# Value-projection prologue: PE warm-up matmuls and the evacuation of the normalisation factor

A Trainium2 kernel in Tile, reviewed for correctness before it was run.

## The reference

~~~python
import jax, jax.numpy as jnp
from jax import lax
import numpy as np
D_MODEL = 1024
BATCH = 1
SEQ = 128
DEPTH = 2
DEC_BATCH = 1
DEC_SEQ = 256
PAST_LEN = 128
GRID_W = 64
N_MIXERS = 2
N_ATTN_LAYERS = (DEPTH + 1) // 2
N_GMLP_LAYERS = DEPTH // 2
N_HEADS = 16
HEAD_DIM = D_MODEL // N_HEADS
NA_ROWS = 8
NA_COLS = 16
Q_BLOCK = 128
CHUNK = 128
GMLP_WIDTH = 2 * D_MODEL
GMLP_GROUPS = 16
GMLP_GROUP_DIM = GMLP_WIDTH // GMLP_GROUPS
FFN_DIM = 2816
CONV_W = 3
EPS = 1e-6
kernel_name = 'hybrid_natten_gmlp_diffusion_step'
def rmsnorm(x, g):
    xf = x.astype(jnp.float32)
    y = xf * lax.rsqrt(jnp.mean(xf * xf, axis=-1, keepdims=True) + EPS)
    return (y * g.astype(jnp.float32)).astype(x.dtype)
def layernorm(x, g):
    xf = x.astype(jnp.float32)
    xc = xf - jnp.mean(xf, axis=-1, keepdims=True)
    y = xc * lax.rsqrt(jnp.mean(xc * xc, axis=-1, keepdims=True) + EPS)
    return (y * g.astype(jnp.float32)).astype(x.dtype)
def adaln(cond, w_ada, b_ada):
    mod = jax.nn.silu(cond) @ w_ada + b_ada
    return jnp.split(mod[:, None, :], 6, axis=-1)
def modulate(h, shift, scale):
    return h * (1 + scale) + shift
def qkv_proj(h, w_qkv):
    B, T, _ = h.shape
    qkv = (h @ w_qkv).reshape(B, T, 3, N_HEADS, HEAD_DIM)
    qkv = jnp.transpose(qkv, (2, 0, 3, 1, 4))
    return qkv[0], qkv[1], qkv[2]
def merge_heads(o):
    B, H, T, Dh = o.shape
    return jnp.transpose(o, (0, 2, 1, 3)).reshape(B, T, H * Dh)
def context_attention(q, k, v):
    B, H, S, Dh = q.shape
    nb = S // Q_BLOCK
    scale = HEAD_DIM ** -0.5
    qb = jnp.moveaxis(q.reshape(B, H, nb, Q_BLOCK, Dh), 2, 0)
    def block(qi):
        s = jnp.einsum('bhqd,bhkd->bhqk', qi, k).astype(jnp.float32) * scale
        p = jax.nn.softmax(s, axis=-1).astype(v.dtype)
        return jnp.einsum('bhqk,bhkd->bhqd', p, v)
    o = lax.map(block, qb)
    return jnp.moveaxis(o, 0, 2).reshape(B, H, S, Dh)
def neighbourhood_attention(q, k, v, k_ctx, v_ctx, rpb):
    B, H, T, Dh = q.shape
    rows = T // GRID_W
    kh = min(NA_ROWS, rows)
    n_win = kh * NA_COLS
    scale = HEAD_DIM ** -0.5
    qg = q.reshape(B, H, rows, GRID_W, Dh)
    kg = k.reshape(B, H, rows, GRID_W, Dh)
    vg = v.reshape(B, H, rows, GRID_W, Dh)
    r_idx = jnp.arange(rows)
    row_start = jnp.clip(r_idx - kh // 2, 0, rows - kh)
    cols = jnp.arange(GRID_W)
    col_start = jnp.clip(cols - NA_COLS // 2, 0, GRID_W - NA_COLS)
    col_idx = col_start[:, None] + jnp.arange(NA_COLS)[None, :]
    col_off = col_idx - cols[:, None] + (NA_COLS - 1)
    def row_block(args):
        q_r, r, rs = args
        k_blk = lax.dynamic_slice_in_dim(kg, rs, kh, axis=2)
        v_blk = lax.dynamic_slice_in_dim(vg, rs, kh, axis=2)
        k_win = k_blk[:, :, :, col_idx, :]
        v_win = v_blk[:, :, :, col_idx, :]
        row_off = rs + jnp.arange(kh) - r + (NA_ROWS - 1)
        bias = jnp.transpose(rpb[:, row_off][:, :, col_off], (0, 2, 1, 3))
        s_win = (jnp.einsum('bhqd,bhiqjd->bhqij', q_r, k_win).astype(jnp.float32) * scale
                 + bias.astype(jnp.float32)).reshape(B, H, GRID_W, n_win)
        s_ctx = jnp.einsum('bhqd,bhcd->bhqc', q_r, k_ctx).astype(jnp.float32) * scale
        p = jax.nn.softmax(jnp.concatenate([s_win, s_ctx], axis=-1), axis=-1).astype(v.dtype)
        p_win = p[..., :n_win].reshape(B, H, GRID_W, kh, NA_COLS)
        p_ctx = p[..., n_win:]
        return (jnp.einsum('bhqij,bhiqjd->bhqd', p_win, v_win)
                + jnp.einsum('bhqc,bhcd->bhqd', p_ctx, v_ctx))
    o = lax.map(row_block, (jnp.moveaxis(qg, 2, 0), r_idx, row_start))
    return jnp.moveaxis(o, 0, 2).reshape(B, H, T, Dh)
def chunk_gmlp(h, w_in, g_v, w_s, b_s, w_out):
    B, T, _ = h.shape
    nc = T // CHUNK
    z = jax.nn.gelu(h @ w_in)
    u, vv = jnp.split(z, 2, axis=-1)
    vv = layernorm(vv, g_v).reshape(B, nc, CHUNK, GMLP_GROUPS, GMLP_GROUP_DIM)
    mixed = jnp.einsum('gpq,bnqgc->bnpgc', w_s, vv) + jnp.transpose(b_s)[:, :, None]
    return (u * mixed.reshape(B, T, GMLP_WIDTH)) @ w_out
def conv_ffn(h, w_up, w_conv, b_conv, w_down):
    T = h.shape[1]
    a = h @ w_up
    pad = CONV_W // 2
    ap = jnp.pad(a, ((0, 0), (pad, pad), (0, 0)))
    a = sum(ap[:, j:j + T] * w_conv[j] for j in range(CONV_W)) + b_conv
    g, val = jnp.split(a, 2, axis=-1)
    return (jax.nn.silu(g) * val) @ w_down
def setup_inputs(seed: int = 0) -> dict:
    key = jax.random.key(seed)
    ks = jax.random.split(key, 24)
    D, E, F, G = D_MODEL, GMLP_WIDTH, FFN_DIM, GMLP_GROUPS
    nrm = jax.random.normal
    return {
        'x_prompt': nrm(ks[0], (BATCH, SEQ, D), jnp.float32),
        'x_sample': nrm(ks[1], (DEC_BATCH, DEC_SEQ, D), jnp.float32),
        'cache_k': nrm(ks[2], (DEC_BATCH, N_ATTN_LAYERS, N_HEADS, PAST_LEN, HEAD_DIM), jnp.float32),
        'cache_v': nrm(ks[3], (DEC_BATCH, N_ATTN_LAYERS, N_HEADS, PAST_LEN, HEAD_DIM), jnp.float32),
        'c': nrm(ks[4], (DEC_BATCH, D), jnp.float32),
        'c_ctx': nrm(ks[5], (D,), jnp.float32),
        'w_ada': nrm(ks[6], (DEPTH, D, 6 * D), jnp.float32) * D ** -0.5,
        'b_ada': nrm(ks[7], (DEPTH, 6 * D), jnp.float32) * 0.01,
        'norm_mix_g': 1.0 + 0.02 * nrm(ks[8], (DEPTH, D), jnp.float32),
        'norm_ffn_g': 1.0 + 0.02 * nrm(ks[9], (DEPTH, D), jnp.float32),
        'norm_final_g': 1.0 + 0.02 * nrm(ks[10], (D,), jnp.float32),
        'w_qkv': nrm(ks[11], (N_ATTN_LAYERS, D, 3 * D), jnp.float32) * D ** -0.5,
        'w_attn_out': nrm(ks[12], (N_ATTN_LAYERS, D, D), jnp.float32) * D ** -0.5,
        'rpb': 0.2 * nrm(ks[13], (N_ATTN_LAYERS, N_HEADS, 2 * NA_ROWS - 1, 2 * NA_COLS - 1), jnp.float32),
        'w_gmlp_in': nrm(ks[14], (N_GMLP_LAYERS, D, 2 * E), jnp.float32) * D ** -0.5,
        'g_gmlp_v': 1.0 + 0.02 * nrm(ks[15], (N_GMLP_LAYERS, E), jnp.float32),
        'w_spatial': nrm(ks[16], (N_GMLP_LAYERS, G, CHUNK, CHUNK), jnp.float32) * CHUNK ** -0.5,
        'b_spatial': 1.0 + 0.01 * nrm(ks[17], (N_GMLP_LAYERS, G, CHUNK), jnp.float32),
        'w_gmlp_out': nrm(ks[18], (N_GMLP_LAYERS, E, D), jnp.float32) * E ** -0.5,
        'w_ffn_up': nrm(ks[19], (DEPTH, D, 2 * F), jnp.float32) * D ** -0.5,
        'w_ffn_conv': nrm(ks[20], (DEPTH, CONV_W, 2 * F), jnp.float32) * CONV_W ** -0.5,
        'b_ffn_conv': 0.01 * nrm(ks[21], (DEPTH, 2 * F), jnp.float32),
        'w_ffn_down': nrm(ks[22], (DEPTH, F, D), jnp.float32) * F ** -0.5,
    }
def reference(x_prompt, x_sample, cache_k, cache_v, c, c_ctx, w_ada, b_ada, norm_mix_g,
              norm_ffn_g, norm_final_g, w_qkv, w_attn_out, rpb, w_gmlp_in, g_gmlp_v,
              w_spatial, b_spatial, w_gmlp_out, w_ffn_up, w_ffn_conv, b_ffn_conv, w_ffn_down):
    x = x_prompt
    ks_new, vs_new = [], []
    for l in range(DEPTH):
        sm, cm, gm, sf, cf, gf = adaln(c_ctx[None, :], w_ada[l], b_ada[l])
        h = modulate(rmsnorm(x, norm_mix_g[l]), sm, cm)
        j = l // N_MIXERS
        if l % N_MIXERS == 0:
            q, k, v = qkv_proj(h, w_qkv[j])
            mix = merge_heads(context_attention(q, k, v)) @ w_attn_out[j]
            ks_new.append(k)
            vs_new.append(v)
        else:
            mix = chunk_gmlp(h, w_gmlp_in[j], g_gmlp_v[j], w_spatial[j], b_spatial[j], w_gmlp_out[j])
        x = x + gm * mix
        h = modulate(rmsnorm(x, norm_ffn_g[l]), sf, cf)
        x = x + gf * conv_ffn(h, w_ffn_up[l], w_ffn_conv[l], b_ffn_conv[l], w_ffn_down[l])
    y_prompt = rmsnorm(x, norm_final_g)
    state_k = jnp.stack(ks_new, axis=1)
    state_v = jnp.stack(vs_new, axis=1)
    x = x_sample
    for l in range(DEPTH):
        sm, cm, gm, sf, cf, gf = adaln(c, w_ada[l], b_ada[l])
        h = modulate(rmsnorm(x, norm_mix_g[l]), sm, cm)
        j = l // N_MIXERS
        if l % N_MIXERS == 0:
            q, k, v = qkv_proj(h, w_qkv[j])
            o = neighbourhood_attention(q, k, v, cache_k[:, j], cache_v[:, j], rpb[j])
            mix = merge_heads(o) @ w_attn_out[j]
        else:
            mix = chunk_gmlp(h, w_gmlp_in[j], g_gmlp_v[j], w_spatial[j], b_spatial[j], w_gmlp_out[j])
        x = x + gm * mix
        h = modulate(rmsnorm(x, norm_ffn_g[l]), sf, cf)
        x = x + gf * conv_ffn(h, w_ffn_up[l], w_ffn_conv[l], b_ffn_conv[l], w_ffn_down[l])
    y_sample = rmsnorm(x, norm_final_g)
    return (y_prompt, y_sample, state_k, state_v)
_drawn_inputs = setup_inputs
def setup_inputs(seed=0):
    import zlib
    import numpy as np
    out = dict(_drawn_inputs(seed))
    spreads = {}
    factors = {'norm_mix_g': 3.261,
     'norm_ffn_g': 2.982,
     'norm_final_g': 24.02,
     'rpb': 22.872,
     'g_gmlp_v': 186.898,
     'b_spatial': 200.0,
     'b_ffn_conv': 7.213,
     'cache_k': 8.0,
     'cache_v': 8.0}
    for name, (base, spread) in spreads.items():
        noise = np.random.default_rng([zlib.crc32(name.encode()), seed]).standard_normal(out[name].shape)
        drawn = base * np.exp(spread * noise) if base else spread * noise
        out[name] = __import__('jax').numpy.asarray(drawn.astype(out[name].dtype))
    for name, factor in factors.items():
        out[name] = (out[name] * factor).astype(out[name].dtype)
    return out
~~~

## The kernel before

This version passed the check below.

~~~python
from contextlib import ExitStack
import concourse.bass as bass
import concourse.tile as tile
from concourse import mybir
from concourse.masks import make_identity
from concourse._compat import with_exitstack
F32 = mybir.dt.float32
F32R = mybir.dt.float32r
BF16 = mybir.dt.bfloat16
AF = mybir.ActivationFunctionType
ALU = mybir.AluOpType
AX = mybir.AxisListType
P = 128
D = 1024
KD = D // P
NPR = 128
NSA = 256
NT = NPR + NSA
GROUPS = ((0, 0, NPR), (1, NPR, NT))
HD = 64
NPAIR = 8
E2 = 2048
NG = 16
FF = 2816
KF = FF // P
EPS = 1e-6
NEG = -1e30
SM, CM, GM, SF, CF, GF = range(6)
O_MIXG, O_FFNG, O_FIN, O_GV, O_CW, O_CB = 0, 16, 32, 40, 56, 320
NPRM = 408
ADA_BUFS = 4
@with_exitstack
def backbone(ctx: ExitStack, tc: tile.TileContext, xT_in, cond_in, condr_in, b_ada_in, prm_in,
             ckT_in, cv_in, wsT_in, bs_in, rpb_in, w_ada, w_ada0, w_adaT, w_qk, w_v, w_o, w_gu, w_gv,
             w_gout, w_up, w_down, yT_out, skT_out, sv_out):
    nc = tc.nc
    PSUM = bass.MemoryType.PSUM
    cst = ctx.enter_context(tc.tile_pool(name="cst", bufs=1))
    stg = ctx.enter_context(tc.tile_pool(name="stg", bufs=3))
    whp = ctx.enter_context(tc.tile_pool(name="whp", bufs=5))
    wlp = ctx.enter_context(tc.tile_pool(name="wlp", bufs=5))
    adp = ctx.enter_context(tc.tile_pool(name="adp", bufs=ADA_BUFS))
    hp = ctx.enter_context(tc.tile_pool(name="hp", bufs=1))
    tmp = ctx.enter_context(tc.tile_pool(name="tmp", bufs=1))
    ps_mm = ctx.enter_context(tc.tile_pool(name="ps_mm", bufs=3, space=PSUM))
    ps_sc = ctx.enter_context(tc.tile_pool(name="ps_sc", bufs=2, space=PSUM))
    ps_ta = ctx.enter_context(tc.tile_pool(name="ps_ta", bufs=1, space=PSUM))
    ps_tb = ctx.enter_context(tc.tile_pool(name="ps_tb", bufs=1, space=PSUM))
    ps_ad = ctx.enter_context(tc.tile_pool(name="ps_ad", bufs=1, space=PSUM))
    def bank(pool):
        return pool.tile([P, 512], F32, name="bank", tag="bank")
    cond = cst.tile([P, KD, 2], F32, name="cond")
    nc.gpsimd.dma_start(cond, cond_in)
    xp = [cst.tile([P, 2, NT], F32, name=f"x{k}") for k in range(0, KD, 2)]
    x = [xp[k // 2][:, k % 2, :] for k in range(KD)]
    for k in range(KD // 2):
        nc.sync.dma_start(xp[k], xT_in[:, 2 * k:2 * k + 2, :])
    zero = cst.tile([P, 1], F32, name="zero")
    nc.vector.memset(zero, 0.0)
    nc.scalar.activation(zero, zero, AF.Silu)
    cond_s = cst.tile([P, KD, 32], F32, name="cond_s")
    nc.vector.memset(cond_s, 0.0)
    nc.scalar.activation(cond_s[:, :, 0:2], cond, AF.Silu)
    ident = cst.tile([P, P], F32, name="ident")
    make_identity(nc, ident)
    ones = cst.tile([P, P], F32, name="ones")
    nc.vector.memset(ones, 1.0)
    warm = bank(ps_ad)
    for _ in range(18):
        nc.tensor.matmul(warm[:, :P], ones, ones, start=True, stop=True)
    mhalf = cst.tile([P, 4], F32, name="mhalf")
    nc.vector.memset(mhalf, -0.5)
    def col(o):
        return prm[:, o:o + 1]
    def load(src, ahead=0):
        a, b = src.shape[1], src.shape[2]
        n = a * b
        st = stg.tile([P, 1024], F32, name="st", tag="st")
        hi = whp.tile([P, 1024], F32R, name="hi", tag="hi")
        nc.sync.dma_start(st[:, :n].rearrange("p (a b) -> p a b", b=b), src)
        lo = wlp.tile([P, 1024], F32R, name="lo", tag="lo")
        with tc.high_priority(ahead):
            nc.scalar.copy(hi[:, :n], st[:, :n])
            nc.vector.tensor_tensor(lo[:, :n], st[:, :n], hi[:, :n].bitcast(F32), ALU.subtract)
        return (hi[:, :n].rearrange("p (a b) -> p a b", b=b),
                lo[:, :n].rearrange("p (a b) -> p a b", b=b))
    def mac(out, a, b, start, stop):
        nc.tensor.matmul(out, a[0], b[0], start=start, stop=False)
        nc.tensor.matmul(out, a[0], b[1], start=False, stop=False)
        nc.tensor.matmul(out, a[1], b[0], start=False, stop=stop)
    def split(hi, lo, src):
        nc.scalar.copy(hi, src)
        nc.vector.tensor_tensor(lo, src, hi.bitcast(F32), ALU.subtract)
    mods = [cst.tile([P, 6, KD, 2], F32, name=f"mod{l}") for l in range(2)]
    def gain(l, pc, ks):
        g = (O_MIXG if pc == CM else O_FFNG) + 8 * l
        n = ks.stop - ks.start
        nc.vector.scalar_tensor_tensor(
            mods[l][:, pc, ks], mods[l][:, pc, ks], 1.0,
            prm[:, g + ks.start:g + ks.stop].unsqueeze(2).to_broadcast([P, n, 2]),
            ALU.add, ALU.mult)
    def ada_load(f, pool):
        w = []
        for hf in range(2):
            st = pool.tile([P, D], F32, name="adw", tag="adw")
            w.append(st.rearrange("p (a b) -> p a b", b=256))
            nc.sync.dma_start(w[hf], w_ada0[f, hf])
        return w
    w_first = ada_load(0, adp)
    b_ada = cst.tile([P, 2, 48], F32, name="b_ada")
    nc.sync.dma_start(b_ada, b_ada_in)
    prm = cst.tile([P, NPRM], F32, name="prm")
    nc.sync.dma_start(prm, prm_in)
    def ada_block(f, w, tpool=ps_tb):
        pa = bank(ps_ad)
        for kk in range(4):
            for hf in range(2):
                for q in range(2):
                    j = 2 * hf + q
                    tc.keep_in_program_order(
                        nc.tensor.matmul(pa[32 * j:32 * j + 32, 0:P], cond_s[:, 4 * hf + kk, :],
                                         w[hf][:, kk, P * q:P * q + P], start=(kk == 0),
                                         stop=(kk == 3), tile_position=(0, 32 * j)))
        sb = tmp.tile([P, 256], F32, name="ada_sb", tag="ada_sb")
        nc.scalar.copy(sb[:, :P], pa[:, :P])
        tp = bank(tpool)
        nc.tensor.transpose(tp[:, :P], sb[:, :P], ident)
        t = tp[:, :P].rearrange("p (h q r) -> p h q r", h=2, r=32)
        m = mods[0][:, 0:2, f]
        nc.vector.tensor_tensor(m, t[:, 0, :, 0:2],
                                b_ada[:, 0, 0:16].rearrange("p (q k) -> p q k", q=2)[:, :, f]
                                .unsqueeze(2).to_broadcast([P, 2, 2]), ALU.add)
        nc.vector.tensor_tensor(m, m, t[:, 1, :, 0:2], ALU.add)
        gain(0, CM, slice(f, f + 1))
    class Ada:
        def __init__(self):
            order = [(0, GM), (0, SF), (0, CF)]
            self.todo = [(l, pc, k) for l, pc in order for k in range(KD)]
            self.ready = []
            self.pa = self.done = None
        def load(self, n):
            for _ in range(n):
                if len(self.ready) == ADA_BUFS:
                    return
                l, pc, k = self.todo.pop(0)
                t = adp.tile([P, D], F32, name="adw", tag="adw")
                nc.sync.dma_start(t, w_ada[k * P:(k + 1) * P, (pc - GM) * D:(pc - GM + 1) * D])
                self.ready.append((l, pc, k, t))
        def run(self, n):
            for _ in range(n):
                if not self.ready:
                    self.load(1)
                self.one(*self.ready.pop(0))
        def one(self, l, pc, k, t):
            self.flush()
            if k == 0:
                self.pa = bank(ps_ad)
            for j in range(4):
                nc.tensor.matmul(self.pa[32 * j:32 * j + 32, 0:256], cond_s[:, k, :],
                                 t[:, 256 * j:256 * j + 256], start=(k == 0),
                                 stop=(k == KD - 1), tile_position=(0, 32 * j))
            if k == KD - 1:
                sb = tmp.tile([P, 256], F32, name="ada_sb", tag="ada_sb")
                nc.scalar.copy(sb, self.pa[:, 0:256])
                self.done = (l, pc, sb)
        def flush(self):
            if self.done is None:
                return
            l, pc, sb = self.done
            self.done = None
            tp = bank(ps_tb)
            for b in range(2):
                nc.tensor.transpose(tp[:, b * P:(b + 1) * P], sb[:, b * P:(b + 1) * P], ident)
            m = mods[l][:, pc]
            nc.vector.tensor_tensor(
                m.rearrange("p (j b) c -> p j b c", b=2),
                tp[:, 0:256].rearrange("p (b j r) -> p j b r", b=2, r=32)[:, :, :, 0:2],
                b_ada[:, l, pc * 8:pc * 8 + 8].rearrange("p (j b) -> p j b", b=2)
                .unsqueeze(3).to_broadcast([P, 4, 2, 2]), ALU.add)
            if pc == CF:
                gain(l, pc, slice(0, KD))
    ada = Ada()
    class AdaV:
        def __init__(self):
            self.cs = self.junk = None
            def both(l, p, q):
                return [(l, pc, k) for k in range(KD) for pc in (p, q)]
            def one(l, p):
                return [(l, p, k) for k in range(KD)]
            self.todo = (both(1, SM, CM)[:8]
                         + [t for k in range(KD) for t in ((0, GF, k), both(1, SM, CM)[8 + k])]
                         + one(1, GM) + both(1, SF, CF) + one(1, GF))
        def start(self, pool):
            self.cs = [pool.tile([P, D], F32, name=f"cs{c}") for c in range(2)]
            self.junk = pool.tile([P, D], BF16, name="junk")
            for c in range(2):
                nc.sync.dma_start(self.cs[c], condr_in[c:c + 1, :].partition_broadcast(P))
                nc.scalar.activation(self.cs[c], self.cs[c], AF.Silu)
        def run(self, n):
            for _ in range(n):
                l, pc, k = self.todo.pop(0)
                t = adp.tile([P, D], F32, name="adw", tag="adw")
                nc.sync.dma_start(t, w_adaT[l, pc, k])
                m = mods[l][:, pc, k]
                for c in range(2):
                    tc.keep_in_program_order(nc.vector.tensor_tensor_reduce(
                        self.junk, t, self.cs[c], 1.0, 0.0, ALU.mult, ALU.add, m[:, c:c + 1]))
                nc.vector.tensor_scalar(m, m, b_ada[:, l, pc * 8 + k:pc * 8 + k + 1], None, ALU.add)
                if pc in (CM, CF):
                    gain(l, pc, slice(k, k + 1))
    ada_v = AdaV()
    def mod(l, pc, k, c):
        return mods[l][:, pc, k, c:c + 1]
    sq = {}
    def square(k, tag="t384"):
        if k == 0:
            sq["acc"] = tmp.tile([P, NT], F32, name="sqacc", tag="sqacc")
            nc.scalar.activation(sq["acc"], x[k], AF.Square)
            return
        t = tmp.tile([P, NT], F32, name="t384", tag=tag, bufs=2 if tag == "t384" else 1)
        nc.scalar.activation(t, x[k], AF.Square)
        if k < KD - 1:
            nc.vector.tensor_tensor(sq["acc"], sq["acc"], t, ALU.add)
        else:
            sq["last"] = t
    def sums(pin=False):
        ss = bank(ps_tb)
        for i, src in enumerate((sq["acc"], sq["last"])):
            for b in range(3):
                mm = nc.tensor.matmul(ss[:, 2 * b:2 * b + 2], src[:, b * P:(b + 1) * P], ones[:, 0:2],
                                 start=(i == 0 and b == 0), stop=(i == 1 and b == 2))
                if pin:
                    tc.keep_in_program_order(mm)
        return ss
    def rms(ss=None, pin=False):
        if ss is None:
            ss = sums()
        v = tmp.tile([P, 4], F32, name="rv", tag="rv", bufs=2)
        r = rsqrt(ss[:, 0:6].rearrange("p (b c) -> p b c", c=2)[:, :, 0], v[:, 0:3], 1.0 / D)
        R = bank(ps_tb)
        for b in range(3):
            mm = nc.tensor.matmul(R[:, b * P:(b + 1) * P], r[:, b:b + 1].to_broadcast([P, P]), ident,
                                  start=True, stop=True)
            if pin and b == 0:
                tc.keep_in_program_order(mm)
        return R
    def rsqrt(src, v, scale):
        n = v.shape[1]
        nc.vector.tensor_scalar(v, src, scale, EPS, ALU.mult, ALU.add)
        y = tmp.tile([P, 4], F32, name="ry", tag="ry", bufs=2)[:, :n]
        nc.gpsimd.tensor_tensor(y, v, mhalf[:, :n], ALU.pow)
        t = tmp.tile([P, 4], F32, name="rt", tag="rt", bufs=2)[:, :n]
        nc.vector.tensor_tensor(t, y, y, ALU.mult)
        nc.vector.scalar_tensor_tensor(t, t, -0.5, v, ALU.mult, ALU.mult)
        r = tmp.tile([P, 4], F32, name="rr", tag="rr", bufs=2)[:, :n]
        nc.vector.scalar_tensor_tensor(r, t, 1.5, y, ALU.add, ALU.mult)
        return r
    hhi = hp.tile([P, KD, NT + 2], F32R, name="hhi")
    hlo = hp.tile([P, KD, NT + 2], F32R, name="hlo")
    def modulated(l, shift, scale, k, R):
        u = tmp.tile([P, NT], F32, name="t384", tag="t384", bufs=2)
        for c, a, b in GROUPS:
            nc.vector.scalar_tensor_tensor(u[:, a:b], x[k][:, a:b], mod(l, scale, k, c),
                                           R[:, a:b], ALU.mult, ALU.mult)
            nc.scalar.activation(hhi[:, k, a:b], u[:, a:b], AF.Identity,
                                 bias=mod(l, shift, k, c))
            nc.vector.scalar_tensor_tensor(hlo[:, k, a:b], u[:, a:b], mod(l, shift, k, c),
                                           hhi[:, k, a:b].bitcast(F32),
                                           ALU.add, ALU.subtract)
    def early(nxt, k):
        l, shift, scale = nxt
        split(hhi[:, k, NT:], hlo[:, k, NT:], mods[l][:, shift, k])
        for c, a, b in GROUPS:
            g = mod(l, scale, k, c)
            nc.scalar.activation(hhi[:, k, a:b], x[k][:, a:b], AF.Copy, scale=g)
            nc.vector.scalar_tensor_tensor(hlo[:, k, a:b], x[k][:, a:b], g,
                                           hhi[:, k, a:b].bitcast(F32), ALU.mult, ALU.subtract)
    def norm_first(nxt, units):
        w = [load(u) for u in units]
        Rp = rms()
        R = tmp.tile([P, NT], F32, name="R0", tag="R0")
        nc.scalar.copy(R, Rp[:, :NT])
        ps = [bank(q) for q in (ps_mm, ps_mm, ps_sc, ps_ta)[:len(w)]]
        for k in range(KD):
            for wi, p in zip(w, ps):
                mac(p[:, :NT + 2], wsel(wi, k, slice(0, P)), h(k, slice(0, NT + 2)),
                    k == 0, k == KD - 1)
        for k in range(KD):
            modulated(*nxt, k, R)
        return ps, R
    def late(ps, R, wkp):
        t = wkp.tile([P, NT], F32, name="lt", tag="lt")
        c = wkp.tile([P, 2], F32, name="lc", tag="lc")
        nc.vector.tensor_tensor(t, ps[:, :NT], R, ALU.mult)
        nc.vector.tensor_copy(c, ps[:, NT:NT + 2])
        return t, c
    def h(k, s=slice(0, NT)):
        return hhi[:, k, s], hlo[:, k, s]
    def residual(l, gate, m, ps, nxt=None):
        for c, a, b in GROUPS:
            nc.vector.scalar_tensor_tensor(x[m][:, a:b], ps[:, a:b], mod(l, gate, m, c),
                                           x[m][:, a:b], ALU.mult, ALU.add)
        square(m)
        if nxt is not None:
            early(nxt, m)
        if l == 1 and gate == GF:
            nc.scalar.activation(x[m], x[m], AF.Copy, scale=col(O_FIN + m))
    def wsel(w, k, s):
        return w[0][:, k, s], w[1][:, k, s]
    def project_values(V, vp):
        warm = bank(ps_ad)
        def keep_warm(src, n):
            for _ in range(n):
                tc.keep_in_program_order(
                    nc.tensor.matmul(warm[:, :P], src[:, :P], ones, start=True, stop=True))
        aw = {0: w_first}
        ws = {0: load(w_v[0])}
        for f in (1, 2):
            aw[f] = ada_load(f, vp)
        for k in range(KD):
            square(k, ("t384", "t384", "R0")[k % 3])
        ss = sums(True)
        keep_warm(sq["last"], 5)
        ada_block(0, aw.pop(0), ps_ta)
        Rp = rms(ss, True)
        R = tmp.tile([P, NT], F32, name="R0", tag="R0")
        nc.scalar.copy(R, Rp[:, :NT])
        acc = [bank(q) for q in (ps_mm, ps_mm, ps_mm, ps_sc, ps_sc, ps_ta)]
        for k in range(KD):
            modulated(0, SM, CM, k, R if k else Rp)
            if k + 1 < KD:
                ws[k + 1] = load(w_v[k + 1])
            if k + 3 < KD:
                aw[k + 3] = ada_load(k + 3, vp)
            w = ws.pop(k)
            for part, (ih, iw) in enumerate(((0, 0), (1, 0), (0, 1))):
                for half in range(2):
                    for b in range(3):
                        tc.keep_in_program_order(nc.tensor.matmul(
                            acc[3 * half + b], h(k, slice(b * P, (b + 1) * P))[ih],
                            w[iw][:, half, :], start=(k == 0 and part == 0),
                            stop=(k == KD - 1 and part == 2)))
            for f in (k + 2,) if k else (1, 2):
                if f in aw:
                    ada_block(f, aw.pop(f))
        for b in range(3):
            for half in range(2):
                nc.scalar.copy(V[:, b, 512 * half:512 * half + 512], acc[3 * half + b])
        nc.gpsimd.dma_start(sv_out, V[:, 0, :])
    def attention(V, pool, wkp):
        mask = pool.tile([P, 64], F32, name="mask")
        nc.gpsimd.memset(mask, 0.0)
        for rr in range(2):
            mk = mask[64 * rr:64 * rr + 64]
            nc.gpsimd.affine_select(out=mk[:, 0:48], in_=mk[:, 0:48], pattern=[[1, 48]],
                                    compare_op=ALU.is_ge, fill=NEG, base=8,
                                    channel_multiplier=-1)
            nc.gpsimd.affine_select(out=mk[:, 16:64], in_=mk[:, 16:64], pattern=[[-1, 48]],
                                    compare_op=ALU.is_ge, fill=NEG, base=7 - 16,
                                    channel_multiplier=1)
        cv = pool.tile([P, D], F32, name="cv")
        ohi = [pool.tile([P, NT], F32R, name=f"ohi{t}") for t in range(NPAIR)]
        olo = [pool.tile([P, NT], F32R, name=f"olo{t}") for t in range(NPAIR)]
        nc.sync.dma_start(cv, cv_in)
        allm = slice(0, P)
        HS = (slice(0, HD), slice(HD, P))
        def keys(t):
            kT = wkp.tile([P, 512], F32, name="kT", tag="kT", bufs=2)
            nc.sync.dma_start(kT[:, NT:512], ckT_in[:, t, :])
            w = load(w_qk[1, t])
            pk = bank(ps_mm)
            for k in range(KD):
                mac(pk[:, :NT], wsel(w, k, allm), h(k), k == 0, k == KD - 1)
            nc.scalar.copy(kT[:, 0:NT], pk[:, :NT])
            nc.gpsimd.dma_start(skT_out[:, t, :], kT[:, 0:NPR])
            ks = [wkp.tile([P, 512], F32R, name="ks", tag=f"ks{hh}", bufs=2) for hh in range(2)]
            for hh in range(2):
                a, b = HS[hh], HS[1 - hh]
                nc.scalar.copy(ks[hh][a], kT[a])
                nc.vector.tensor_tensor(ks[hh][b], kT[a], ks[hh][a].bitcast(F32), ALU.subtract)
            return ks
        def queries(t):
            w = load(w_qk[0, t])
            pq = bank(ps_mm)
            for k in range(KD):
                mac(pq[:, :NT], wsel(w, k, allm), h(k), k == 0, k == KD - 1)
            qd = [wkp.tile([P, NT], F32R, name="qd", tag=f"qd{hh}", bufs=2) for hh in range(2)]
            ql = wkp.tile([P, NT], F32R, name="ql", tag="ql", bufs=2)
            for hh in range(2):
                a, b = HS[hh], HS[1 - hh]
                nc.scalar.activation(qd[hh][a], pq[a, :NT], AF.Copy, scale=HD ** -0.5)
                nc.scalar.activation(qd[hh][b], pq[a, :NT], AF.Copy, scale=HD ** -0.5)
                nc.vector.scalar_tensor_tensor(ql[a], pq[a, :NT], HD ** -0.5,
                                               qd[hh][a].bitcast(F32), ALU.mult, ALU.subtract)
            return qd, ql
        def score(out, hh, q, ks, qs, cs):
            qd, ql = q
            a = HS[hh]
            nc.tensor.matmul(out, qd[hh][:, qs], ks[hh][:, cs], start=True, stop=False)
            nc.tensor.matmul(out, ql[a, qs], ks[hh][a, cs], start=False, stop=True)
        def bias(t):
            btr = wkp.tile([P, 2, 6, 64], F32, name="btr", tag="btr", bufs=1)
            for rr in range(2):
                for hh in range(2):
                    nc.sync.dma_start(
                        btr[64 * rr:64 * rr + 64, hh],
                        bass.AP(rpb_in.tensor,
                                rpb_in.offset + (2 * t + hh) * 465 + (5 - rr) * 31 - 48,
                                [[1, 64], [31, 6], [1, 64]]))
            bt = wkp.tile([P, 2, 6, 64], F32, name="bt", tag="bt", bufs=2)
            nc.vector.tensor_tensor(bt.rearrange("p h s c -> p (h s) c"),
                                    btr.rearrange("p h s c -> p (h s) c")[:, :, ::-1],
                                    mask.unsqueeze(1).to_broadcast([P, 12, 64]), ALU.add)
            return bt
        def softmax(dst, s, nm, st):
            sm, rs = st[:, 2:3], st[:, 3:4]
            nc.scalar.activation(dst, s, AF.Exp, bias=nm, accum_out=sm)
            nc.vector.reciprocal(rs, sm)
            nc.vector.tensor_scalar(dst, dst, rs, None, ALU.mult)
        def scores(t, hh, q, ks, bt):
            pr = wkp.tile([P, 2, NT], F32, name="pr", tag="pr", bufs=4)
            pc = wkp.tile([P, NPR], F32, name="pc", tag="pc", bufs=4)
            st = wkp.tile([P, 3, 4], F32, name="st", tag="st", bufs=4)
            for b in range(2):
                sc = bank(ps_sc)
                score(sc[:, :NT], hh, q, ks, slice(NPR + b * P, NPR + b * P + P),
                      slice(NPR, 512))
                if b == 0:
                    score(sc[:, NT:512], hh, q, ks, slice(0, NPR), slice(0, NPR))
                m1, nm = st[:, b, 0:1], st[:, b, 1:2]
                nc.vector.tensor_tensor_reduce(
                    sc[:, 0:NSA], sc[:, 0:NSA],
                    bt[:, hh, 2 - 2 * b:6 - 2 * b, :].rearrange("p s c -> p (s c)"),
                    1.0, -3e38, ALU.add, ALU.max, m1)
                nc.vector.tensor_reduce(nm, sc[:, NSA:NT], AX.X, ALU.max, negate=True)
                nc.vector.scalar_tensor_tensor(nm, m1, -1.0, nm, ALU.mult, ALU.min)
                softmax(pr[:, b, :], sc[:, :NT], nm, st[:, b])
                if b == 0:
                    nm = st[:, 2, 1:2]
                    nc.vector.tensor_reduce(nm, sc[:, NT:512], AX.X, ALU.max, negate=True)
                    softmax(pc, sc[:, NT:512], nm, st[:, 2])
            return pr, pc
        def values(t, ps):
            pv = bank(ps_mm)
            for hh in range(2):
                pr, pc = ps[hh]
                hs = slice(64 * hh, 64 * hh + 64)
                pT = wkp.tile([P, 896], F32, name="pT", tag="pT", bufs=2)
                ta = bank(ps_ta)
                for kb in range(2):
                    for b in range(2):
                        o = kb * 256 + b * P
                        nc.tensor.transpose(ta[:, o:o + P], pr[:, b, kb * P:kb * P + P], ident)
                nc.scalar.copy(pT[:, 0:512], ta)
                tb = bank(ps_tb)
                for b in range(2):
                    nc.tensor.transpose(tb[:, b * P:b * P + P], pr[:, b, 256:384], ident)
                nc.tensor.transpose(tb[:, 256:384], pc, ident)
                nc.scalar.copy(pT[:, 512:896], tb[:, :384])
                vs = slice(P * t + 64 * hh, P * t + 64 * hh + 64)
                nc.tensor.matmul(pv[hs, 0:NPR], V[:, 0, vs], pT[:, 768:896], start=True, stop=True,
                                 tile_position=(0, 64 * hh))
                for i, vv in enumerate((V[:, 1, vs], V[:, 2, vs], cv[:, vs])):
                    nc.tensor.matmul(pv[hs, NPR:NT], vv, pT[:, 256 * i:256 * i + 256],
                                     start=(i == 0), stop=(i == 2), tile_position=(0, 64 * hh))
            split(ohi[t], olo[t], pv[:, :NT])
        kT, qT, bt = keys(0), queries(0), bias(0)
        old = None
        for t in range(NPAIR):
            new = [scores(t, 0, qT, kT, bt)]
            if t < NPAIR - 1:
                kT2 = keys(t + 1)
                bt2 = bias(t + 1)
            new.append(scores(t, 1, qT, kT, bt))
            if t < NPAIR - 1:
                qT, kT, bt = queries(t + 1), kT2, bt2
            if old is not None:
                values(t - 1, old)
            old = new
            ada.load(3)
            ada.run(3)
        ada.flush()
        head = []
        for m in range(KD):
            w = load(w_o[m])
            po = bank(ps_mm if m != 2 else ps_sc)
            n = KD - 1 if m < 3 else KD
            for k in range(n):
                mac(po[:, :NT], wsel(w, k, allm), (ohi[k], olo[k]), k == 0, k == KD - 1)
            if m < 3:
                head.append((w, po))
            else:
                residual(0, GM, m, po, (0, SF, CF))
            if m == 1:
                values(NPAIR - 1, old)
            if m == 2:
                for i, (w, po) in enumerate(head):
                    mac(po[:, :NT], wsel(w, KD - 1, allm), (ohi[-1], olo[-1]), False, True)
                    residual(0, GM, i, po, (0, SF, CF))
    def conv(l, i, ps, wkp, tag):
        t = wkp.tile([P, NT], F32, name=tag, tag=tag)
        cw = [col(O_CW + (l * 3 + j) * 44 + i) for j in range(3)]
        nc.scalar.activation(t, ps[:, :NT], AF.Identity, bias=col(O_CB + l * 44 + i), scale=cw[1])
        for _, a, b in GROUPS:
            nc.vector.scalar_tensor_tensor(t[:, a + 1:b], ps[:, a:b - 1], cw[0], t[:, a + 1:b],
                                           ALU.mult, ALU.add)
            nc.vector.scalar_tensor_tensor(t[:, a:b - 1], ps[:, a + 1:b], cw[2], t[:, a:b - 1],
                                           ALU.mult, ALU.add)
        return t
    def ffn(l, pool, wkp, fill):
        ahi = [pool.tile([P, NT], F32R, name=f"ahi{i}") for i in range(KF)]
        alo = [pool.tile([P, NT], F32R, name=f"alo{i}") for i in range(KF)]
        allm = slice(0, P)
        def gate(i, pg, pv):
            g = conv(l, i, pg, wkp, "cg")
            v = conv(l, KF + i, pv, wkp, "cv")
            nc.scalar.activation(g, g, AF.Silu)
            nc.vector.tensor_tensor(g, g, v, ALU.mult)
            nc.scalar.copy(ahi[i], g)
            nc.vector.tensor_tensor(alo[i], g, ahi[i].bitcast(F32), ALU.subtract)
        order = [j for i in range(KF) for j in (i, KF + i)]
        ps, R = norm_first((l, SF, CF), [w_up[l, j] for j in order[:4]])
        def joined(p):
            t, c = late(p, R, wkp)
            for i, a, b in GROUPS:
                nc.scalar.activation(t[:, a:b], t[:, a:b], AF.Identity, bias=c[:, i:i + 1])
            return t
        for i in range(2):
            gate(i, joined(ps[2 * i]), joined(ps[2 * i + 1]))
        for n, j in enumerate(order[4:], 4):
            i = n // 2
            w = load(w_up[l, j], 50)
            ps.append(bank(ps_mm if i % 2 == 0 else ps_sc))
            for k in range(KD):
                mac(ps[n][:, :NT], wsel(w, k, allm), h(k), k == 0, k == KD - 1)
            if n % 2:
                gate(i, ps[n - 1], ps[n])
                if fill and 5 <= i < 21 and i % 2:
                    ada_v.run(1)
        for m in range(KD):
            ada_v.run(2 if fill else 1)
            ps = bank(ps_mm if m % 2 else ps_sc)
            for k0, kn in ((0, 8), (8, 8), (16, 6)):
                w = load(w_down[l, m, :, k0:k0 + kn, :])
                for kk in range(kn):
                    k = k0 + kk
                    mac(ps[:, :NT], wsel(w, kk, allm), (ahi[k], alo[k]), k == 0, k == KF - 1)
            residual(l, GF, m, ps, (1, SM, CM) if l == 0 else None)
    def gmlp(pool, wkp):
        vn = [pool.tile([P, 3, 512], F32, name="vn", tag="q", bufs=5) for _ in range(4)]
        bst = pool.tile([P, 3, 4, 6], F32, name="bst")
        mv = pool.tile([P, 3, 2], F32, name="mv")
        mhi = [pool.tile([P, NT], F32R, name=f"mhi{g}") for g in range(NG)]
        mlo = []
        ps, R = norm_first((1, SM, CM), [w_gu[g] for g in range(4)])
        us = []
        for g in range(4):
            t, c = late(ps[g], R, wkp)
            u = pool.tile([P, NT], F32, name=f"u{g}")
            for i, a, b in GROUPS:
                nc.scalar.activation(u[:, a:b], t[:, a:b], AF.Gelu_apprx_tanh, bias=c[:, i:i + 1])
            us.append(u)
        for q in range(4):
            acc = [bank(ps_mm) for _ in range(3)]
            for s in range(4):
                w = load(w_gv[q, s])
                for kk in range(2):
                    k = 2 * s + kk
                    for b in range(3):
                        mac(acc[b], h(k, slice(b * P, (b + 1) * P)), wsel(w, kk, slice(0, 512)),
                            k == 0, k == KD - 1)
            ada_v.run(3)
            for b in range(3):
                d = vn[q][:, b, :]
                nc.scalar.activation(d, acc[b], AF.Gelu_apprx_tanh)
                nc.vector.bn_stats(bst[:, b, q, :], d)
        for b in range(3):
            nc.vector.bn_aggr(mv[:, b, :], bst[:, b])
        rstd = rsqrt(mv[:, :, 1], tmp.tile([P, 4], F32, name="rv", tag="rv", bufs=2)[:, 0:3], 1.0)
        for q in range(4):
            for b in range(3):
                d = vn[q][:, b, :]
                nc.vector.tensor_scalar(d, d, mv[:, b, 0:1], rstd[:, b:b + 1],
                                        ALU.subtract, ALU.mult)
        allm = slice(0, P)
        for g in range(NG):
            if g % 2 == 0:
                ws = wkp.tile([P, 2, P], F32, name="ws", tag="ws")
                nc.sync.dma_start(ws, wsT_in[:, g:g + 2, :])
                bs = wkp.tile([P, 2, P], F32, name="bs", tag="bs")
                nc.sync.dma_start(bs, bs_in[g:g + 2, :].partition_broadcast(P))
            if g < 4:
                u = us[g]
            else:
                w = load(w_gu[g])
                pu = bank(ps_mm)
                for k in range(KD):
                    mac(pu[:, :NT], wsel(w, k, allm), h(k), k == 0, k == KD - 1)
                u = wkp.tile([P, NT], F32, name="u", tag="u", bufs=1)
                nc.scalar.activation(u, pu[:, :NT], AF.Gelu_apprx_tanh)
            pm = bank(ps_sc)
            for b in range(3):
                nc.tensor.matmul(pm[:, b * P:b * P + P], vn[g // 4][:, b, (g % 4) * P:(g % 4) * P + P],
                                 ws[:, g % 2, :], start=True, stop=True)
            m = wkp.tile([P, 3, P], F32, name="m", tag="m")
            nc.vector.scalar_tensor_tensor(
                m, pm[:, :NT].rearrange("p (b c) -> p b c", c=P), col(O_GV + g),
                bs[:, g % 2, :].unsqueeze(1).to_broadcast([P, 3, P]), ALU.mult, ALU.add)
            m2 = m.rearrange("p b c -> p (b c)")
            nc.vector.tensor_tensor(m2, m2, u, ALU.mult)
            if g % 4 == 0:
                lo4 = pool.tile([P, 4, NT], F32R, name="mlo", tag="q", bufs=5)
            mlo.append(lo4[:, g % 4, :])
            split(mhi[g], mlo[g], m2)
            if g > 3 and g % 2:
                ada_v.run(1)
        for m in range(KD):
            if m < 6:
                ada_v.run(1)
            ps = bank(ps_mm if m % 2 else ps_sc)
            for k0 in (0, 8):
                w = load(w_gout[m, :, k0:k0 + 8, :])
                for kk in range(KD):
                    k = k0 + kk
                    mac(ps[:, :NT], wsel(w, kk, allm), (mhi[k], mlo[k]), k == 0, k == NG - 1)
            residual(1, GM, m, ps, (1, SF, CF))
    with tc.tile_pool(name="v", bufs=1) as vpool:
        V = vpool.tile([P, 3, D], F32, name="V")
        with tc.tile_pool(name="vw", bufs=6) as wkp:
            project_values(V, wkp)
        with tc.tile_pool(name="att", bufs=1) as pool, tc.tile_pool(name="attw", bufs=2) as wkp:
            attention(V, pool, wkp)
    csp = ctx.enter_context(tc.tile_pool(name="cs", bufs=1))
    ada_v.start(csp)
    with tc.tile_pool(name="ffn0", bufs=1) as pool, tc.tile_pool(name="ffn0w", bufs=2) as wkp:
        ffn(0, pool, wkp, True)
    with tc.tile_pool(name="gm", bufs=1) as pool, tc.tile_pool(name="gmw", bufs=2) as wkp:
        gmlp(pool, wkp)
    with tc.tile_pool(name="ffn1", bufs=1) as pool, tc.tile_pool(name="ffn1w", bufs=2) as wkp:
        ffn(1, pool, wkp, False)
    R = rms()
    for k in range(KD):
        nc.vector.tensor_tensor(x[k], x[k], R[:, :NT], ALU.mult)
        (nc.sync, nc.scalar)[k % 2].dma_start(yT_out[:, k, :], x[k])
def _layout(inp):
    import numpy as np
    A = {n: np.asarray(a) for n, a in inp.items()}
    def feat(a):
        a = a.reshape(a.shape[:-1] + (a.shape[-1] // P, P))
        return np.moveaxis(a, -1, 0)
    xx = np.concatenate([A["x_prompt"][0], A["x_sample"][0]], axis=0)
    xT = xx.T.reshape(KD, P, NT).transpose(1, 0, 2)
    cond = feat(np.stack([A["c_ctx"], A["c"][0]])).transpose(0, 2, 1)
    prm = np.concatenate([
        feat(A["norm_mix_g"]).reshape(P, -1), feat(A["norm_ffn_g"]).reshape(P, -1),
        feat(A["norm_final_g"]), feat(A["g_gmlp_v"][0]),
        feat(A["w_ffn_conv"]).reshape(P, -1), feat(A["b_ffn_conv"]).reshape(P, -1)], axis=1)
    ckT = A["cache_k"][0, 0].reshape(NPAIR, 2, P, HD).transpose(1, 3, 0, 2).reshape(P, NPAIR, P)
    cv = A["cache_v"][0, 0].transpose(1, 0, 2).reshape(P, D)
    wsT = A["w_spatial"][0].transpose(2, 0, 1)
    def units(w):
        k, m = w.shape
        return w.reshape(k // P, P, m // P, P).transpose(2, 1, 0, 3)
    w_qkv, w_gin, w_ada = A["w_qkv"][0], A["w_gmlp_in"][0], A["w_ada"]
    w_ada0 = w_ada[0, :, :2 * D].reshape(2, 4, P, 2, KD, P).transpose(4, 0, 2, 1, 3, 5)
    w_adaT = w_ada.reshape(2, D, 6, KD, P).transpose(0, 2, 3, 4, 1)
    return {
        "xT": xT, "cond": cond, "condr": np.stack([A["c_ctx"], A["c"][0]]),
        "b_ada": feat(A["b_ada"]), "prm": prm, "ckT": ckT, "cv": cv,
        "wsT": wsT, "bs": A["b_spatial"][0], "rpb": A["rpb"][0, :, :, ::-1], "w_ada": w_ada[0, :, 2 * D:5 * D],
        "w_ada0": w_ada0.reshape(KD, 2, P, 4, 256), "w_adaT": w_adaT,
        "w_qk": units(w_qkv[:, :2 * D]).reshape(2, NPAIR, P, KD, P),
        "w_v": w_qkv[:, 2 * D:].reshape(KD, P, 2, 512),
        "w_o": units(A["w_attn_out"][0]),
        "w_gu": units(w_gin[:, :E2]),
        "w_gv": w_gin[:, E2:].reshape(4, 2, P, 4, 512).transpose(3, 0, 2, 1, 4),
        "w_gout": units(A["w_gmlp_out"][0]),
        "w_up": np.stack([units(w) for w in A["w_ffn_up"]]),
        "w_down": np.stack([units(w) for w in A["w_ffn_down"]]),
    }
_OUTS = (("yT", (P, KD, NT)), ("skT", (P, NPAIR, NPR)), ("sv", (P, D)))
def kernel(**inputs):
    import numpy as np
    import concourse.bacc as bacc
    from concourse.bass_utils import run_bass_kernel_spmd
    nc = bacc.Bacc("TRN2", target_bir_lowering=False, num_devices=1)
    arrays, args = {}, []
    for name, a in _layout(inputs).items():
        a = np.ascontiguousarray(a)
        arrays[f"in_{name}"] = a
        args.append(nc.dram_tensor(f"in_{name}", a.shape, mybir.dt.from_np(a.dtype),
                                   kind="ExternalInput").ap())
    for name, shape in _OUTS:
        args.append(nc.dram_tensor(f"out_{name}", shape, F32, kind="ExternalOutput").ap())
    with tile.TileContext(nc) as tc:
        backbone(tc, *args)
    r = run_bass_kernel_spmd(nc, [arrays], core_ids=[0]).results[0]
    yT = r["out_yT"].transpose(1, 0, 2).reshape(D, NT)
    y = yT.T
    sk = r["out_skT"].reshape(2, HD, NPAIR, NPR).transpose(2, 0, 3, 1).reshape(1, 1, 16, NPR, HD)
    sv = r["out_sv"].reshape(NPR, 16, HD).transpose(1, 0, 2).reshape(1, 1, 16, NPR, HD)
    return (np.ascontiguousarray(y[:NPR])[None], np.ascontiguousarray(y[NPR:])[None],
            np.ascontiguousarray(sk), np.ascontiguousarray(sv))
~~~

## The change

The change keeps the tensor engine busy through the wait between the first normalisation and the first value-projection matmul. A second burst of dummy matmuls follows the broadcast of the reciprocal RMS, and each burst now takes its own bank from `ps_ad`. The copy of that broadcast into SBUF moves behind the first feature block's modulation, which reads PSUM directly. The first real matmuls can then start sooner, and the arithmetic stays the same.

~~~diff
--- before.py
+++ after.py
@@ -307,10 +307,10 @@
             nc.scalar.activation(x[m], x[m], AF.Copy, scale=col(O_FIN + m))
     def wsel(w, k, s):
         return w[0][:, k, s], w[1][:, k, s]
     def project_values(V, vp):
-        warm = bank(ps_ad)
         def keep_warm(src, n):
+            warm = bank(ps_ad)
             for _ in range(n):
                 tc.keep_in_program_order(
                     nc.tensor.matmul(warm[:, :P], src[:, :P], ones, start=True, stop=True))
         aw = {0: w_first}
@@ -322,13 +322,15 @@
         ss = sums(True)
         keep_warm(sq["last"], 5)
         ada_block(0, aw.pop(0), ps_ta)
         Rp = rms(ss, True)
+        keep_warm(ones, 6)
         R = tmp.tile([P, NT], F32, name="R0", tag="R0")
-        nc.scalar.copy(R, Rp[:, :NT])
         acc = [bank(q) for q in (ps_mm, ps_mm, ps_mm, ps_sc, ps_sc, ps_ta)]
         for k in range(KD):
             modulated(0, SM, CM, k, R if k else Rp)
+            if k == 0:
+                nc.scalar.copy(R, Rp[:, :NT])
             if k + 1 < KD:
                 ws[k + 1] = load(w_v[k + 1])
             if k + 3 < KD:
                 aw[k + 3] = ada_load(k + 3, vp)
~~~

## The check

The check is the build for the chip, then a run in the instruction-level simulator with its race detector on. The run must end, and the outputs must be finite and agree with the reference within bounds. The ways it can end:

A. it passes
B. a data race: two accesses to the same memory (SBUF, PSUM or DRAM) that nothing orders, a PSUM bank conflict among them
C. a semaphore race: a wait that different increments can meet, or an increment or clear that is not ordered with a wait and can change what the wait sees
D. deadlock or hang: instructions wait on each other for ever, whether the build finds the cycle, the simulator stops, or the run times out
E. NaN or inf turns up in an output or on the way
F. wrong values: finite, but they differ from the reference by more than the check allows
G. a read of memory that was never written or still holds another tile's data, or an access out of bounds
H. the build refuses the kernel: no space, an operand or instruction that the hardware rules do not allow, or a check of the builder such as low-precision accumulation
I. the chip stops the program with an error

## The review, before the run

**`ps_ad`, one slot.** This is the riskiest area. The pool has `bufs=1` and one tag.
- Up to the loop, its tiles are first written in this order: the 18-matmul warm-up tile, burst 1 (5 matmuls), `pa` of `ada_block(0)`, burst 2 (6 matmuls). `pa` of blocks 1 and 2 follow inside the loop.
- Before the change, one `warm` tile was made at the top of `project_values`. Had that tile been reused for burst 2, it would have stayed live across `ada_block(0)`. `pa` would then have waited for a tile whose last writer was pinned behind `pa`. Moving `warm = bank(ps_ad)` inside `keep_warm` avoids that.
- Burst 2 needs `pa` released, which means `nc.scalar.copy(sb[:, :P], pa[:, :P])` must have finished. That copy needs only the 16 matmuls of block 0, all earlier in the pinned PE order, and the first use of `ada_sb`. There is no cycle.
- Block 1's `pa` needs only burst 2's own matmuls done. Nothing reads the warm tile.

**Pinned PE order.** The order is sums (6), burst 1, `ada_block(0)` (16), the `b == 0` broadcast of `rms`, burst 2, then the 18 matmuls of `k == 0`. The unpinned broadcasts `b == 1, 2` and the transpose of block 0 do not depend on burst 2. They can issue before it. The `k == 0` matmuls wait for `hhi`/`hlo`, which need all three broadcasts, and those depend on nothing later.

**`ps_tb`, one slot.** `ss` is released after the first `tensor_scalar` of `rsqrt`, and then `Rp` takes the bank. `Rp` has three readers: two VectorE reads in `modulated(0, SM, CM, 0, Rp)` and the ScalarE copy. The next tenant is the transpose tile of `ada_block(1)`, which waits for all three. None of the readers depends on that transpose.

**Same-bank reads of `Rp`.** This place deserves the least trust. VectorE and ScalarE both read one bank, and the Trainium skill's PSUM page says that even two reads collide. The old code had the same pair in the opposite order. Tile tracks same-bank pairs within a tensor and orders them in program order. The change therefore makes the copy wait for the two VectorE reads, where previously the VectorE reads waited for the copy. `softmax` on `sc` already relies on the same protection.

**`R` written later.** `R` is allocated before the loop and first written in trip 0, after `modulated`. The expression `R if k else Rp` reads `R` only from `k == 1`, after `nc.scalar.copy(R, Rp[:, :NT])` in code order. There is no uninitialised read. Its slot `R0` was last held by the square of `k == 5`, which is consumed by the add into `sqacc`.

**`t384`, two slots.** The squares of `k == 6` and `k == 7` hold them. `sq["last"]` is the `k == 7` tile and is read by sums and burst 1. Modulation's `u` for `k == 0` takes the older slot and `u` for `k == 1` the other. Burst 2 reads `ones`, so it does not lengthen the life of `sq["last"]`.

**`ps_ta`.** The transpose tile of block 0 frees before `acc[5]` is first written, as before.

**PSUM written-bits.** Burst 2 writes columns 0–127 on all partitions with `start=True`. Each quadrant of the next `pa` begins with `start=(kk == 0)`, which clears that quadrant's bits. Burst 1 followed by block 0 already had this pattern.

**Shapes and dtypes.** `ones` is [128, 128] fp32, so `src[:, :P]` is the whole tile. The output is 128 fp32 columns in one bank. The eight PSUM banks still add up (3+2+1+1+1).

**Numerics.** Every consumer reads the same values as before, and the dummy results are never read.

**Semaphores.** Tile generates all of them, and no manual wait or increment is added.

Chances: A 93%, B 2%, C 0.5%, D 2.5%, E 0.3%, F 0.5%, G 0.5%, H 0.5%, I 0.2%.

Forecast: A

## The result

The version passed the check. It also gave the right result on a Trainium2 chip.

## An earlier try

An earlier version of this change deadlocked:

~~~text
DeadlockException: Deadlock detected!
Tile bank_203 (needed by I-204, InstMatmult from kernel.py::121) is waiting for a slot of tag 'bank' (without tag= or offset=, a tile's tag is its name) of pool 'ps_ad' (bufs=1); all of that tag's slots are held by bank_154.
Tile adw_350 (needed by I-351, InstDMACopy from kernel.py::107) is waiting for a slot of tag 'adw' (without tag= or offset=, a tile's tag is its name) of pool 'vw' (bufs=6); all of that tag's slots are held by adw_161, adw_163, adw_165, adw_167, adw_267, adw_269.
Tile hi_522 (needed by I-525, InstTensorCopy from kernel.py::83) is waiting for a slot of tag 'hi' (without tag= or offset=, a tile's tag is its name) of pool 'whp' (bufs=5); all of that tag's slots are held by hi_156, hi_262, hi_345, hi_404, hi_463.
Tile st_732 (needed by I-734, InstDMACopy from kernel.py::80) is waiting for a slot of tag 'st' (without tag= or offset=, a tile's tag is its name) of pool 'stg' (bufs=3); all of that tag's slots are held by st_521, st_580, st_635.
[cut]
~~~

From that version to this one:

~~~diff
--- before.py
+++ after.py
@@ -308,8 +308,8 @@
     def wsel(w, k, s):
         return w[0][:, k, s], w[1][:, k, s]
     def project_values(V, vp):
-        warm = bank(ps_ad)
         def keep_warm(src, n):
+            warm = bank(ps_ad)
             for _ in range(n):
                 tc.keep_in_program_order(
                     nc.tensor.matmul(warm[:, :P], src[:, :P], ones, start=True, stop=True))
~~~

## Which parts matter

Each of these was run through the same check:

- the change without its part at lines 311 to 313 (from `warm = bank(ps_ad)`) of the kernel before: deadlocked ("DeadlockException: Deadlock detected! / Tile bank_203 (needed by I-204, InstMatmult from kernel.py::121) is waiting for a slot of tag 'bank' (without tag= or offset=, a tile's tag is its name) of pool 'ps_ad' (bufs=1); all of that tag's slots are held by bank_154. / Tile adw_350 (needed by I-351, InstDMACopy from kernel.py::107) is waiting for a slot of tag 'adw' (without tag= or offset=, a tile's tag is its name) of pool 'vw' (bufs=6); all of that tag's slots are held by adw_161, adw_163, adw_165, adw_167, adw_267, adw_269.")
- the change without its part at lines 326 to 327 (from `R = tmp.tile([P, NT], F32, name="R0", tag="R0")`) of the kernel before: passed the check
- the change without its part at lines 331 to 331 (from `if k + 1 < KD:`) of the kernel before: was refused by the build ("  line 695, in kernel: with tile.TileContext(nc) as tc:")

## Why

**The one slot of `ps_ad` decides this change.** The pool is made with `bufs=1`. Inside `project_values` its users come in this code order: burst 1 (`keep_warm(sq["last"], 5)`), the `pa` of `ada_block(0, aw.pop(0), ps_ta)`, burst 2 (`keep_warm(ones, 6)`), then the `pa` tiles of the later blocks. With `warm = bank(ps_ad)` inside `keep_warm`, each burst owns a tile whose last access is that burst's own last matmul. Every tenant finishes before the next one starts.

**The small slip is the earlier try.** There one `warm`, made at the top of `project_values`, served both bursts. The report says `bank_203` waits while the slot is held by `bank_154`.
- The holder, `bank_154`, is `warm`: it is numbered two before `hi_156`, the `hi` tile of the first `load` in the function, whose `st` tile takes the number between.
- The waiter, `bank_203`, is the `pa` of `ada_block(0)`. It comes after `adw_161` to `adw_167`, the four halves of `ada_load` for blocks 1 and 2. It comes before `adw_267`, the load of block 3 in trip `k = 0`. Block 1 runs only after that load.

In code order the holder's first use precedes the waiter, and its last use, burst 2, follows it. The slot frees only after burst 2. Burst 2 and the matmuls of `pa` are both under `tc.keep_in_program_order`, so burst 2 cannot go ahead of `pa`. `pa` cannot start without the slot, and the cycle closes.

The other printed lines fit as consequences. `adw_350` is the load of block 4 in trip `k = 1`. All six slots of `vw` are held by blocks 1, 2 and 3, whose matmuls stand behind `pa`. The five `hi` tiles are the weights of trips 0 to 4.

The run that keeps the rest of the change but leaves the tile hoisted deadlocks with the same message. The kernel before hoisted the tile too and passed, because its only burst ended before `ada_block(0)`. The fault needed both a shared tile and a second burst on the far side of another tenant. Whether an unpinned burst 2 would have escaped was not run.

**`R`.** It is now first written in trip 0 by `nc.scalar.copy(R, Rp[:, :NT])`. The expression `R if k else Rp` keeps trip 0 off it, and trip 1 reads it after the write in code order. Leaving out the copy in the loop made the build refuse the kernel. In that variant trips 1 to 7 read a tile that nothing writes. The printed traceback line gives no reason, so that cause comes from the code.

**`Rp` in `ps_tb`, one slot.** Its readers are two VectorE instructions of `modulated` and the copy, all before the transpose of `ada_block(1)` in code order. None needs that transpose, so the bank frees. The dependency tracking orders the same-bank pair.

**What the partial run adds.** The variant without burst 2, and with the old copy kept beside the new one, also passed. Neither burst 2 nor the removal of the early copy is needed for right values. In that run `R` was copied in both places.

**What is not settled.** No timing is printed, so nothing shows that the tensor engine gains by the change. Moving the copy of `R` behind the later blocks was not run.

## On a chip

The Trainium skill's PSUM page says that VectorE and ScalarE reads of one bank and quadrant at the same time collide on the chip, so the order between `modulated` in trip 0 and the copy of `Rp` matters there. This version also gave the right result on a Trainium2 chip, but whether the warm-up bursts keep the array's clock up rests on nothing shown.

## The review in hindsight

The forecast was right. The deciding step is in the `ps_ad` paragraph: "Had that tile been reused for burst 2, it would have stayed live across `ada_block(0)`." The review listed the tenants of the single slot in code order and saw that a shared tile would have its last use behind `pa`. It then concluded that the move into `keep_warm` removes the cycle. The earlier try and the run with the tile hoisted both deadlocked at the place it described.

It gave the least trust to the two engines reading `Rp`. That pair turned out harmless, and the review closed it with the ordering of same-bank accesses. Its check that `R` is read only from `k == 1` is consistent with the refused build of the variant that lacks the copy.

## What to carry to other kernels

When a second use is added to a tile in a one-slot pool, list the pool's tenants in code order and see whether another tenant's first write falls between the tile's first and last use. If it does, and that write and the tile's last use are pinned in program order, the tile holds the slot for a use that waits behind the very tenant that needs the slot. Allocating a fresh tile for each burst ends each lifetime before the next tenant begins. When a write is moved later, check that every trip that reads the value still comes after it.
